# A change to a kernel

A Trainium2 kernel in Tile. Each change is traced through the code before it is run; then its result is given, and at the end why.

## The inputs

From the reference program:

~~~python
D_MODEL = 1024
BATCH = 1
SEQ = 512
DEPTH = 2
HG_HEADS = 4
HG_DK = 128
HG_DV = 128
HG_WIDTH = HG_HEADS * HG_DK
HG_CHUNK = 64
AT_HEADS = 8
AT_KV_HEADS = 2
AT_HEAD_DIM = 64
AT_WIDTH = AT_HEADS * AT_HEAD_DIM
AT_KV_WIDTH = AT_KV_HEADS * AT_HEAD_DIM
WINDOW = 128
ATT_BLOCK = 128
N_BRANCH = 2
D_FF = 2816
N_NORMS = 6
EPS = 1e-6
IN_SIZES = (HG_WIDTH, HG_WIDTH, HG_WIDTH, HG_WIDTH,
            AT_WIDTH, AT_KV_WIDTH, AT_KV_WIDTH, D_MODEL, D_MODEL)
D_IN = sum(IN_SIZES)
IN_SPLITS = tuple(int(v) for v in np.cumsum(IN_SIZES)[:-1])
D_BRANCH = 512
D_MIX = 3 * D_BRANCH
A_HEADS = 4
A_QK_DIM = 64
A_V_DIM = 2 * A_QK_DIM
A_QK_COLS = A_HEADS * 2 * A_QK_DIM
A_V_COLS = A_HEADS * A_V_DIM
B_HEADS = 4
B_QK_DIM = 64
B_V_DIM = 128
B_QK_COLS = B_HEADS * B_QK_DIM
B_V_COLS = B_HEADS * B_V_DIM
RET_CHUNK = 128
ROPE_BASE = 10000.0
C_GROUPS = 4
C_GROUP_DIM = D_BRANCH // C_GROUPS
POOL_WINDOWS = (2, 4, 8, 16)
NUM_BUCKETS = 32
MAX_DISTANCE = 128
Q_BLOCK = 128
def setup_inputs(seed=0):
    out = dict(first_inputs(seed))
    for name, value in second_inputs(seed + 1).items():
        if name != "x":
            out[name + "_2"] = value
    return out
def setup_inputs(seed=0):
    import zlib
    import numpy as np
    out = dict(_drawn_inputs(seed))
    spreads = {}
    factors = {'attn_sinks': 2.673, 'diff_subln_w_2': 5.914, 'pool_scale_2': 2.741, 'rel_bias_2': 5.241}
    for name, (base, spread) in spreads.items():
        noise = np.random.default_rng([zlib.crc32(name.encode()), seed]).standard_normal(out[name].shape)
        drawn = base * np.exp(spread * noise) if base else spread * noise
        out[name] = __import__('jax').numpy.asarray(drawn.astype(out[name].dtype))
    for name, factor in factors.items():
        out[name] = (out[name] * factor).astype(out[name].dtype)
    return out
~~~

## The kernel

This version passes the check below. Parts that the changes do not touch are left out, as marked.

~~~python
import itertools
import math
from contextlib import ExitStack
import numpy as np
import concourse.bass as bass
import concourse.bacc as bacc
import concourse.tile as tile
from concourse import mybir
from concourse.bass_utils import run_bass_kernel_spmd
from concourse.masks import make_identity
F32 = mybir.dt.float32
F32R = mybir.dt.float32r
AF = mybir.ActivationFunctionType
ALU = mybir.AluOpType
AX = mybir.AxisListType
PSUM = bass.MemoryType.PSUM
DRAM = bass.MemoryType.DRAM
P = 128
T = 512
NT = T // P
KT = 8
EPS = 1e-6
NEG = 1e30
class K:
    pass
def setup(tc, ctx, a):
# ... lines 27 to 30 left out
    k.cp = ctx.enter_context(tc.tile_pool(name="cp", bufs=1))
    k.xp = ctx.enter_context(tc.tile_pool(name="xp", bufs=8))
    k.wp = ctx.enter_context(tc.tile_pool(name="wp", bufs=3))
    k.rp = ctx.enter_context(tc.tile_pool(name="rp", bufs=2))
    k.ps = ctx.enter_context(tc.tile_pool(name="ps", bufs=1, space=PSUM))
    k.ident = k.cp.tile([P, P], F32, name="ident")
    make_identity(nc, k.ident)
    k.ones = k.cp.tile([P, 1], F32, name="ones")
    nc.gpsimd.memset(k.ones, 1.0)
    k.onesr = k.cp.tile([P, P], F32R, name="onesr")
    nc.scalar.copy(k.onesr, k.ones.to_broadcast([P, P]))
    k.eps = k.cp.tile([P, 1], F32, name="eps")
    nc.gpsimd.memset(k.eps, EPS)
    return k
def load_gains(k):
    nc, a = k.nc, k.a
    rows = k.rp.tile([P, T], F32, name="sq", tag="sq", bufs=1)[:, :P]
# ... lines 48 to 63 left out
    k.gT = k.cp.tile([P, P], F32, name="gT")
    nc.vector.tensor_copy(k.gT[:, :n], pt[:, :n])
    k.gTh = k.cp.tile([P, P], F32, name="gTh")
    nc.vector.tensor_scalar(k.gTh[:, :n], k.gT[:, :n], 0.5, None, op0=ALU.mult)
def gains(k, name, idx, n, half=False):
    c = k.gcol[name] + idx * n
    return (k.gTh if half else k.gT)[:, c : c + n]
BANKS = {"mm": 3, "d": 2, "s": 2, "sm": 1}
def bank(k, tag):
    return k.ps.tile([P, T], F32, name=tag, tag=tag, bufs=BANKS[tag])
def psa(k):
    return bank(k, "mm")
def mm3(nc, ps, lh, ll, rh, rl, start, stop):
    nc.tensor.matmul(ps, lh, rh, start=start, stop=False)
    nc.tensor.matmul(ps, lh, rl, start=False, stop=False)
    nc.tensor.matmul(ps, ll, rh, start=False, stop=stop)
def load(k, src, n, w=256):
    return loads(k, [(src, n, w)])[0]
def loads(k, blocks):
    raw = k.wp.tile([P, 2048], F32, name="raw", tag="raw")
    out, c = [], 0
    for src, n, w in blocks:
        v = raw[:, c : c + n * w].rearrange("p (k c) -> p k c", k=n)
        k.nc.sync.dma_start(v, src.rearrange("(k p) c -> p k c", p=P))
        out.append(v)
        c += n * w
    return out
def split(k, s, pool=None):
    n, w = s.shape[1], s.shape[2]
    size = n * w if pool else 1024
    pool = pool or k.wp
    wh = pool.tile([P, size], F32R, name="wh", tag="wh")
    wl = pool.tile([P, size], F32R, name="wl", tag="wl")
    wh = wh[:, : n * w].rearrange("p (k c) -> p k c", k=n)
    wl = wl[:, : n * w].rearrange("p (k c) -> p k c", k=n)
    k.nc.scalar.copy(wh, s)
    k.nsplit += 1
    eng = k.nc.gpsimd if k.pool_every and k.nsplit % k.pool_every == 0 else k.nc.vector
    eng.tensor_tensor(wl, s, wh.bitcast(F32), op=ALU.subtract)
    return wh, wl
def proj(k, ps, w, x, cols=slice(0, T), a=0, b=None):
    wh, wl = w
    xh, xl = x
    n = len(xh)
    for i in range(a, n if b is None else b):
        mm3(k.nc, ps[:, cols], wh[:, i], wl[:, i], xh[i][:, cols], xl[i][:, cols], i == 0, i == n - 1)
HALF = (slice(0, T // 2), slice(T // 2, T))
def tiles_of(k, wsrc, x, w=None):
    n = len(x[0])
    w = min(w or (512 if n == 4 else 256), wsrc.shape[1])
    for c0 in range(0, wsrc.shape[1], w):
        raw = load(k, wsrc[:, c0 : c0 + w], n, w)
        for m in range(w // P):
            ws = split(k, raw[:, :, m * P : (m + 1) * P])
            ps = psa(k)
            proj(k, ps, ws, x)
            yield ps
def pairs_of(k, *srcs):
    for c0 in range(0, srcs[0][0].shape[1], P):
        raws = loads(k, [(wsrc[:, c0 : c0 + P], len(x[0]), P) for wsrc, x in srcs])
        out = []
        for raw, (_, x) in zip(raws, srcs):
            ws = split(k, raw)
            ps = psa(k)
            proj(k, ps, ws, x)
            out.append(ps)
        yield out
def token_tiles(k, wsrc, x, step=None):
    nc = k.nc
    xh, xl = x
    k.pool_every = 1 if step is not None else k.pool_every
    raws = [load(k, wsrc[c * T : (c + 1) * T], 4, T) for c in range(2)]
    cut = lambda c: split(k, raws[c // 2][:, c % 2 * 2 : c % 2 * 2 + 2])
    ws = [None] * 4
    for order, js in (((0, 1, 2, 3), (0, 1)), ((1, 2, 3, 0), (2, 3))):
        ps = [psa(k) for _ in js]
        mark = k.tc.cur_priority
        for n, c in enumerate(order):
            if js[0] == 0 or n == 3:
                ws[c] = cut(c)
            for o, j in zip(ps, js):
                for i in range(2):
                    q = c * 2 + i
                    s = slice(j * P, (j + 1) * P)
                    mm3(nc, o, xh[q][:, s], xl[q][:, s], ws[c][0][:, i], ws[c][1][:, i],
                        n == 0 and i == 0, n == 3 and i == 1)
        if step is not None and js[0] == 0:
            step.part(1, mark)
        yield from zip(js, ps)
        if step is not None and js[0] == 0:
            k.pool_every = 0
            step.part(2)
def proj_halves(k, wsrc, x, take, step, between=None):
    n = len(x[0])
    w = 512 if n == 4 else 256
    per = w // P
    ws, pss = [], []
    with k.tc.tile_pool(name="ph", bufs=5) as p:
        for i in range(KT):
            if i % per == 0:
                raw = load(k, wsrc[:, i * P : i * P + w], n, w)
            ws.append(split(k, raw[:, :, i % per * P : (i % per + 1) * P], p if i > 2 else None))
            pss.append(psa(k))
            proj(k, pss[i], ws[i], x, HALF[0], 0, n - 1 if i < 2 else n)
            if i == 0:
                continue
            for j in (0, 1) if i == 1 else (i,):
                if i == 1:
                    proj(k, pss[j], ws[j], x, HALF[0], n - 1)
                take(0, j, pss[j][:, HALF[0]])
        mark = k.tc.cur_priority
        if between is not None:
            between()
        for i in range(KT):
            ps = psa(k)
            proj(k, ps, ws[i], x, HALF[1])
            take(1, i, ps[:, HALF[1]])
    if step is not None:
        step.part(0, mark)
class Step:
    def __init__(self, k, x32, gn, gc=None, y=None, pool=None):
        self.k, self.x32, self.gn, self.gc, self.y, self.pool = k, x32, gn, gc, y, pool
        self.mark = None
        t = lambda name, shape, **kw: k.rp.tile(shape, F32, name=name, tag=name, **kw)
        self.accs = [t("acc", [P, T]), t("acc", [P, T])] if gc is not None else [None, t("acc", [P, T])]
        self.seen = [[0, 0], [0, 0]]
        self.rs = t("rs", [P, NT])
        self.r = t("r", [P, T])
        if gn is not None:
            self.x = ([k.xp.tile([P, T], F32R, name="xh", tag="xh") for _ in range(KT)],
                      [k.xp.tile([P, T], F32R, name="xl", tag="xl") for _ in range(KT)])
    def square(self, which, th, src):
        nc = self.k.nc
        acc = self.accs[which][:, HALF[th]]
        n = self.seen[which][th]
        self.seen[which][th] = n + 1
        if n == 0:
            nc.scalar.activation(acc, src, AF.Square)
            return
        sq = self.k.rp.tile([P, T // 2], F32, name="sqh", tag="sqh", bufs=2)
        nc.scalar.activation(sq, src, AF.Square)
        nc.vector.tensor_tensor(acc, acc, sq, op=ALU.add)
    def rms(self, which, th, rs, spread=True):
        k, nc = self.k, self.k.nc
        acc = self.accs[which][:, HALF[th]]
        pb = bank(k, "d" if spread else "sm")
        ps = pb[:, T // 2 :]
        for j in range(2):
            js = slice(j * P, (j + 1) * P)
            nc.tensor.matmul(ps[:, j : j + 1], acc[:, js], k.ones[:, 0:1], start=True, stop=True)
        st = k.rp.tile([P, 2, 2], F32, name="st", tag="st")
        nc.scalar.activation(rs, ps[:, :2], AF.Sqrt, scale=1.0 / (KT * P), bias=k.eps[:, 0:1])
        nc.vector.tensor_scalar(st[:, 0], ps[:, :2], 1.0 / (KT * P), EPS, op0=ALU.mult, op1=ALU.add)
        nc.vector.reciprocal(rs, rs)
        nc.vector.tensor_tensor(st[:, 1], rs, rs, op=ALU.mult)
        nc.vector.scalar_tensor_tensor(st[:, 1], st[:, 1], -0.5, st[:, 0], op0=ALU.mult, op1=ALU.mult)
        nc.vector.scalar_tensor_tensor(rs, st[:, 1], 1.5, rs, op0=ALU.add, op1=ALU.mult)
        for j in range(2 if spread else 0):
            nc.tensor.matmul(pb[:, j * P : (j + 1) * P], rs[:, j : j + 1].to_broadcast([P, P]), k.ident,
                             start=True, stop=True)
        return pb[:, : T // 2]
    def part(self, n, mark=None):
        tc = self.k.tc
        if n == 0:
            self.rp = self.rms_y(0, mark)
            self.update(0)
        elif n == 1:
            self.rp = self.rms_y(1, mark)
            self.rms_x(0)
        else:
            self.update(1)
            self.rms_x(1)
            if self.pool is not None:
                self.pool.close()
    def rms_y(self, th, mark):
        tc = self.k.tc
        if self.gc is None:
            return None
        st = self.k.rp.tile([P, 2], F32, name="rsy", tag="rsy")
        with tc.high_priority(tc.cur_priority - (mark or tc.cur_priority)):
            return self.rms(0, th, st)
    def update(self, th):
        k, nc, hs, x32, gn = self.k, self.k.nc, HALF[th], self.x32, self.gn
        for i in range(KT):
            xi = x32[i][:, hs]
            if self.gc is not None:
                yi = self.y[i][:, hs]
                nc.vector.scalar_tensor_tensor(yi, yi, self.gc[:, i : i + 1], self.rp, op0=ALU.mult, op1=ALU.mult)
                nc.vector.tensor_tensor(xi, xi, yi, op=ALU.add)
            if gn is not None:
                hilo(k, self.x[0][i][:, hs], self.x[1][i][:, hs], xi, gn[:, i : i + 1])
    def rms_x(self, th):
        for i in range(KT):
            self.square(1, th, self.x32[i][:, HALF[th]])
        rb = self.rms(1, th, self.rs[:, th * 2 : th * 2 + 2])
        self.k.nc.scalar.copy(self.r[:, HALF[th]], rb)
def hilo(k, h, l, src, scale=None):
    nc = k.nc
    if scale is None:
        nc.scalar.copy(h, src)
        nc.vector.tensor_tensor(l, src, h.bitcast(F32), op=ALU.subtract)
    else:
        nc.scalar.activation(h, src, AF.Copy, scale=scale)
        nc.vector.scalar_tensor_tensor(l, src, scale, h.bitcast(F32), op0=ALU.mult, op1=ALU.subtract)
def load_x(k, x, gn):
    nc = k.nc
    x32 = [k.xp.tile([P, T], F32, name="x32", tag="x32") for _ in range(KT)]
    st = Step(k, x32, gn)
    with k.tc.tile_pool(name="xin", bufs=4) as xi:
        for th in range(2):
            xs = []
            for j in range(2):
                t = xi.tile([P, KT * P], F32, name="xin")
# ... lines 277 to 279 left out
            for i in range(KT):
                pt = bank(k, "s")
                for j in range(2):
                    nc.tensor.transpose(pt[:, j * P : (j + 1) * P], xs[j][:, i * P : (i + 1) * P], k.ident)
                nc.vector.tensor_copy(x32[i][:, HALF[th]], pt[:, : T // 2])
            if th == 0:
                st.part(0)
    return x32, st
FP = 1
def ffn_block(k, x32, st, l, wg, wu, wd, post, gn):
# ... lines 290 to 292 left out
    def weights(m0, n):
        for mp in range(m0, m0 + n, 2):
            raws = [load(k, s[:, mp * P : mp * P + 256], KT) for s in (wg, wu)]
            for m in range(2):
                for raw in raws:
                    yield raw[:, :, m * P : (m + 1) * P]
    def products(ws):
        for w in ws:
            ps = psa(k)
            proj(k, ps, split(k, w), x)
            yield ps
    ws = weights(0, 8)
    with k.tc.tile_pool(name="ea", bufs=2) as ea:
        k.pool_every = FP
        first = [(split(k, next(ws), ea if i < 2 else None), bank(k, t))
                 for i, t in enumerate(("mm", "mm", "mm", "s", "s"))]
        k.pool_every = 0
        for th in range(2):
            mark = k.tc.cur_priority
            for w, ps in first:
                proj(k, ps, w, x, HALF[th])
            if th == 0:
                st.part(1, mark)
# ... lines 316 to 318 left out
    with k.tc.tile_pool(name="ap", bufs=2) as ap:
        y = [None] * KT
        es = ExitStack()
        for ti, (m0, n) in enumerate([(0, 8), (8, 8), (16, 6)]):
            ah, al = [], []
            gen = products(weights(m0, n)) if ti else itertools.chain((ps for _, ps in first), products(ws))
            for psg, psu in zip(gen, gen):
                g1 = ap.tile([P, T], F32, name="g1", tag="g1", bufs=2)
                nc.vector.tensor_tensor(g1, psg, r, op=ALU.mult)
                nc.scalar.activation(g1, g1, AF.Silu)
                u1 = ap.tile([P, T], F32, name="u1", tag="u1", bufs=2)
                nc.vector.tensor_tensor(u1, psu, r, op=ALU.mult)
                nc.gpsimd.tensor_tensor(u1, u1, g1, op=ALU.mult)
                h = ap.tile([P, T], F32R, name="ah", tag="ah", bufs=8)
                lo = ap.tile([P, T], F32R, name="al", tag="al", bufs=8)
                hilo(k, h, lo, u1)
                ah.append(h)
                al.append(lo)
            wds = wd[m0 * P : (m0 + n) * P]
            if ti == 0:
                yp = es.enter_context(k.tc.tile_pool(name="y", bufs=KT, side="right"))
            if ti < 2:
                for i, ps in enumerate(tiles_of(k, wds, (ah, al))):
                    if ti == 0:
                        y[i] = yp.tile([P, T], F32, name="y")
                        nc.scalar.copy(y[i], ps)
                    else:
                        nc.vector.tensor_tensor(y[i], y[i], ps, op=ALU.add)
            else:
                out = Step(k, x32, gn, gains(k, "norm_gains", l * 6 + post, KT, half=True), y, es)
                def take(th, i, ps):
                    yi = y[i][:, HALF[th]]
                    nc.vector.tensor_tensor(yi, yi, ps, op=ALU.add)
                    out.square(0, th, yi)
                proj_halves(k, wds, (ah, al), take, out)
    return out
def gate2(k, tmp, ps, r):
    nc = k.nc
    t = tmp("gt")
    nc.vector.scalar_tensor_tensor(t, ps, 0.5, r, op0=ALU.mult, op1=ALU.mult)
    th = tmp("gth")
    nc.scalar.activation(th, t, AF.Tanh)
    return t, th
def head_norm(k, tmp, o):
    nc = k.nc
    sq = k.rp.tile([P, T], F32, name="sq", tag="sq", bufs=1)
    nc.scalar.activation(sq, o, AF.Square)
    h, l = tmp("hnh", F32R), tmp("hnl", F32R)
    hilo(k, h, l, sq)
    ps = bank(k, "d")
    nc.tensor.matmul(ps, k.onesr, h, start=True, stop=False)
    nc.tensor.matmul(ps, k.onesr, l, start=False, stop=True)
    nc.scalar.activation(sq, ps, AF.Ln, scale=1.0 / P, bias=k.eps[:, 0:1])
    nc.scalar.activation(sq, sq, AF.Exp, scale=-0.5)
    return sq
def silu_gate(k, tmp, ps, r):
    t, th = gate2(k, tmp, ps, r)
    k.nc.vector.scalar_tensor_tensor(t, th, 1.0, t, op0=ALU.add, op1=ALU.mult)
    return t
def gated_norm(k, tmp, po, gcol, ps, r, oh, ol):
    nc = k.nc
    t = silu_gate(k, tmp, ps, r)
    n = head_norm(k, tmp, po)
    nc.gpsimd.tensor_tensor(po, po, n, op=ALU.mult)
    if gcol is None:
        nc.gpsimd.tensor_tensor(po, po, t, op=ALU.mult)
    else:
        nc.vector.scalar_tensor_tensor(po, po, gcol, t, op0=ALU.mult, op1=ALU.mult)
    hilo(k, oh, ol, po)
def maker(pool, bufs):
    return lambda name, dt=F32: pool.tile([P, T], dt, name=name, tag="tmp" + ("r" if dt is F32R else ""), bufs=bufs)
def hgrn_consts():
    m = np.zeros((P, 9, P), np.float32)
    mask = np.zeros((P, 8, P), np.float32)
    u = np.arange(P)[:, None]
    c = np.arange(P)[None, :]
    for lev in range(7):
        b = P >> lev
        mid = (c // b) * b + b // 2
        left = c < mid
        m[:, lev] = np.where(left, (u > c) & (u < mid), (u >= mid) & (u <= c))
        mask[:, lev] = (u // b == c // b) & (u % b < b // 2) & (c % b >= b // 2)
    m[:, 7] = u <= c
    m[:, 8] = u > c
    mask[:, 7] = u == c
    return {"c_m": m.reshape(P, -1), "c_mask": mask.reshape(P, -1)}
def softplus_tail(k, t, src, bias=0.0):
    nc = k.nc
    if isinstance(bias, float):
        nc.scalar.activation(t, src, AF.Abs)
    else:
        nc.scalar.activation(t, src, AF.Identity, bias=bias)
        nc.scalar.activation(t, t, AF.Abs)
    nc.scalar.activation(t, t, AF.Exp, scale=-1.0)
    nc.scalar.activation(t, t, AF.Ln, bias=k.ones[:, 0:1])
    return t
EB = 3
HP = (3, 5)
HN = 0
HB, KB = 3, 3
def hgrn(k, st_, l, v, ox):
    nc, a, tc = k.nc, k.a, k.tc
    x, r, rs = st_.x, st_.r, st_.rs
    w = a["w_in"][l]
    with ExitStack() as st:
        p = st.enter_context(tc.tile_pool(name="hg", bufs=2))
        tmp = maker(p, 4)
        m = p.tile([P, 9 * P], F32R, name="cm", bufs=1)
        mk = p.tile([P, 8 * P], F32, name="cmk", bufs=1)
        for c0, c1 in ((8, 9), (0, 8)):
            cs = slice(c0 * P, c1 * P)
            nc.sync.dma_start(mk[:, : (c1 - c0) * P], a["c_m"][:, cs])
            nc.scalar.copy(m[:, cs], mk[:, : (c1 - c0) * P])
        nc.sync.dma_start(mk, a["c_mask"])
        if l > 0:
            lb = p.tile([P, 6, 4], F32, name="lb", bufs=1)
            c1, L, n1, lnlb, lnoml = (lb[:, i] for i in (0, 1, 2, 3, 4))
            src = a["hgrn_lower_bounds"].rearrange("l (h p) -> (l h) p", p=P)
            hb = p.tile([8, P], F32, name="hb", bufs=1)
            nc.sync.dma_start(hb, src)
            pt = bank(k, "sm")
            nc.tensor.transpose(pt[:, :8], hb, k.ident[:8, :8])
            nc.vector.tensor_copy(n1, pt[:, :4])
            nc.vector.tensor_tensor(c1, n1, pt[:, 4:8], op=ALU.subtract)
            nc.scalar.activation(L, c1, AF.Abs)
            nc.scalar.activation(L, L, AF.Exp, scale=-1.0)
            nc.scalar.activation(L, L, AF.Ln, bias=k.ones[:, 0:1])
            nc.vector.tensor_scalar(n1, c1, -1.0, None, op0=ALU.mult)
            for dst, s in ((lnoml, c1), (lnlb, n1)):
                nc.vector.scalar_tensor_tensor(dst, s, 0.0, L, op0=ALU.min, op1=ALU.subtract)
        gen = pairs_of(k, (w[:, 512:1024], x), (w[:, 0:512], x))
        heads = [None] * 4
        def prologue(h):
            pf, pq = next(gen)
            z = tmp("z")
            nc.vector.tensor_tensor(z, pf, r, op=ALU.mult)
            L = softplus_tail(k, tmp("L"), z)
            kT = p.tile([P, T], F32, name="kT", bufs=HB)
            nc.vector.scalar_tensor_tensor(kT, z, 0.0, L, op0=ALU.max, op1=ALU.add)
            if l > 0:
                nc.scalar.activation(kT, kT, AF.Exp, scale=-1.0, bias=lnoml[:, h : h + 1])
            else:
                nc.scalar.activation(kT, kT, AF.Exp, scale=-1.0)
            nc.vector.scalar_tensor_tensor(z, z, 0.0, L, op0=ALU.min, op1=ALU.subtract)
            if l > 0:
                L = softplus_tail(k, tmp("L"), z, c1[:, h : h + 1])
                nc.vector.tensor_scalar(z, z, c1[:, h : h + 1], 0.0, op0=ALU.add, op1=ALU.max)
                nc.vector.scalar_tensor_tensor(z, z, lnlb[:, h : h + 1], L, op0=ALU.add, op1=ALU.add)
            pt = bank(k, "sm")
            for c in range(NT):
                nc.tensor.transpose(pt[:, c * P : (c + 1) * P], z[:, c * P : (c + 1) * P], k.ident)
            gh = p.tile([P, T], F32R, name="gh")
            gl = p.tile([P, T], F32R, name="gl")
            hilo(k, gh, gl, pt)
            pt = bank(k, "sm")
            for c in range(NT - 1):
                cs = slice(c * P, (c + 1) * P)
                nc.tensor.matmul(pt[:, cs], gh[:, cs], m[:, 8 * P :], start=True, stop=False)
                nc.tensor.matmul(pt[:, cs], gl[:, cs], m[:, 8 * P :], start=False, stop=True)
            kdT = tmp("kdT")
            nc.scalar.activation(kdT[:, : 3 * P], pt[:, : 3 * P], AF.Exp)
            nc.vector.tensor_tensor(kdT[:, : 3 * P], kdT[:, : 3 * P], kT[:, : 3 * P], op=ALU.mult)
            pt = bank(k, "sm")
            for c in range(NT - 1):
                nc.tensor.transpose(pt[:, c * P : (c + 1) * P], kdT[:, c * P : (c + 1) * P], k.ident)
            kd = p.tile([P, 3 * P], F32, name="kd", bufs=KB)
            nc.scalar.copy(kd, pt[:, : 3 * P])
            t, th = gate2(k, tmp, pq, r)
            q = p.tile([P, T], F32, name="q", bufs=HB)
            nc.vector.scalar_tensor_tensor(q, th, 1.0, t, op0=ALU.add, op1=ALU.mult)
            heads[h] = (gh, gl, kT, kd, q)
        es, gends, states = {}, {}, {}
        def decays(h, g):
            gh, gl = heads[h][:2]
            e = p.tile([P, 8, 2, P], F32, name="e", bufs=EB)
            for c in range(2):
                cs = slice((g * 2 + c) * P, (g * 2 + c + 1) * P)
                for b in range(2):
                    ps = bank(k, "d")
                    nc.tensor.matmul(ps, gh[:, cs], m[:, b * T : (b + 1) * T], start=True, stop=False)
                    nc.tensor.matmul(ps, gl[:, cs], m[:, b * T : (b + 1) * T], start=False, stop=True)
                    nc.scalar.activation(e[:, b * 4 : b * 4 + 4, c], ps.rearrange("p (a b) -> p a b", a=4), AF.Exp)
            es[h, g] = e
        def scale(h, g):
            kT, kd, q = heads[h][2:]
            cs = slice(g * 2 * P, (g + 1) * 2 * P)
            e = es[h, g]
            gends[h, g] = p.tile([P, 2], F32, name="gend", bufs=3)
            nc.gpsimd.tensor_copy(gends[h, g], e[:, 7, :, P - 1])
            flat = lambda n: e[:, n].rearrange("p a b -> p (a b)")
            for n in range(7):
# ... lines 510 to 515 left out
        def scores(h, c):
# ... lines 517 to 519 left out
            sm = p.tile([P, 8, P], F32, name="scores")
# ... lines 521 to 535 left out
        def outputs(h, c):
# ... lines 537 to 544 left out
            if c < NT - 1:
                ps = bank(k, "sm")
                nc.tensor.matmul(ps[:, :P], kd[:, cs], v[c][:, hs], start=True, stop=True)
                ns = p.tile([P, P], F32, name="ns", bufs=3)
# ... lines 549 to 557 left out
        for i in range(len(units) + 3):
            for c in range(2):
                for u, f in ((at(i - 3), outputs), (at(i - 2), scores)):
                    if u:
                        f(u[0], u[1] * 2 + c)
            if i in HP and HN == 1:
                prologue(HP.index(i) + 2)
            if at(i - 1):
                scale(*at(i - 1))
            if i in HP and HN == 0:
                prologue(HP.index(i) + 2)
            if at(i):
                decays(*at(i))
def attn_consts():
    d = (np.arange(P)[:, None] + P - np.arange(2 * P)[None, :]).astype(np.float32)
    return {"c_dm": np.where((d >= 0) & (d < P), d, np.float32(NEG))}
def window_attention(k, x, rs, r, l, oh, ol):
    nc, a, tc = k.nc, k.a, k.tc
    w = a["w_in"][l]
    H = 64
    with ExitStack() as st:
        p = st.enter_context(tc.tile_pool(name="at", bufs=2))
        dm = p.tile([P, 2 * P], F32, name="dm", bufs=1)
        nc.sync.dma_start(dm, a["c_dm"])
        sink = p.tile([P, 8], F32, name="sink", bufs=1)
        src = a["attn_sinks"]
        nc.sync.dma_start(sink, bass.AP(src.tensor, src.offset + l * 8, [[0, P], [1, 8]]))
        v = p.tile([P, NT, P], F32, name="v", bufs=1)
        for ps in tiles_of(k, w[:, 2688:2816], x):
            t = p.tile([P, T], F32, name="tq", bufs=1)
# ... lines 588 to 593 left out
        for ps in tiles_of(k, w[:, 2560:2688], x):
            t = p.tile([P, T], F32, name="tq", bufs=1)
            nc.vector.tensor_tensor(t, ps, r, op=ALU.mult)
            for b in (0, 1):
                s = slice(b * H, b * H + H)
                o = slice(H - b * H, 2 * H - b * H)
                h_ = p.tile([P, T], F32R, name="kh", bufs=2)
                l_ = p.tile([P, T], F32R, name="kl", bufs=2)
# ... lines 602 to 608 left out
        for g in range(2):
            qs = []
            for i in range(2):
                t = p.tile([P, T], F32, name="tq", bufs=1)
                nc.vector.scalar_tensor_tensor(t, next(qgen), 0.125, r, op0=ALU.mult, op1=ALU.mult)
                for b in (0, 1):
                    s = slice(b * H, b * H + H)
                    o = slice(H - b * H, 2 * H - b * H)
                    qt = p.tile([P, T], F32R, name="qs", bufs=4)
# ... lines 618 to 620 left out
            for j in range(NT):
                k0 = 0 if j > 0 else P
                nk = 2 * P - k0
                s = p.tile([P, 4, 2 * P], F32, name="s")
# ... lines 625 to 636 left out
                sc = p.tile([P, 3, 4], F32, name="sc")
# ... lines 638 to 651 left out
                for b in blocks:
# ... lines 653 to 655 left out
                    th = p.tile([P, T], F32, name="pth", bufs=3)
# ... lines 657 to 664 left out
def branch_gate(k, tmp, wb, o, wg, x, r, m, parts=None):
    nc = k.nc
    for i, (pg, py) in enumerate(pairs_of(k, (wg, x), (wb, o))):
        t, th = gate2(k, tmp, pg, r)
        if parts is None:
            nc.vector.scalar_tensor_tensor(m[i], th, 1.0, py, op0=ALU.add, op1=ALU.mult)
        else:
            nc.vector.scalar_tensor_tensor(t, th, 1.0, py, op0=ALU.add, op1=ALU.mult)
            nc.vector.tensor_tensor(m[i], m[i], t, op=ALU.add)
            hilo(k, parts[0][i], parts[1][i], m[i], 0.5)
def mixer1(k, x32, st, l, gn):
# ... lines 676 to 679 left out
    with ExitStack() as es:
        parts = lambda t: [t[:, i] for i in range(4)]
        with tc.tile_pool(name="m1x", bufs=4) as px:
            v = []
            for j, ps in token_tiles(k, w[:, 1024:1536], x, st):
                t = px.tile([P, T], F32, name="v")
                nc.scalar.activation(t, ps, AF.Copy, scale=rs[:, j : j + 1])
                v.append(t)
            ox = [px.tile([P, T], F32, name="ox") for _ in range(4)]
            hgrn(k, st, l, v, ox)
            pm = ep.enter_context(tc.tile_pool(name="m1m", bufs=KT, side="right"))
            m = [pm.tile([P, T], F32, name="m") for _ in range(KT)]
            p = es.enter_context(tc.tile_pool(name="m1", bufs=1, side="right"))
            hh, hl, oh, ol = (p.tile([P, 4, T], F32R, name=n) for n in ("hh", "hl", "oh", "ol"))
            hg = gains(k, "hgrn_head_gain", l, 1)
            with tc.tile_pool(name="m1g", bufs=1) as pg:
# ... lines 696 to 698 left out
        pa = es.enter_context(tc.tile_pool(name="m1a", bufs=1, side="right"))
        tmp = maker(pa, 3)
        window_attention(k, x, rs, r, l, oh, ol)
        px = ep2.enter_context(tc.tile_pool(name="m1h", bufs=KT))
        mh = [px.tile([P, T], F32R, name="mh") for _ in range(KT)]
        ml = [px.tile([P, T], F32R, name="ml") for _ in range(KT)]
        branch_gate(k, tmp, a["w_branch_hgrn"][l], (parts(hh), parts(hl)), w[:, 2816:3840], x, r, m)
        branch_gate(k, tmp, a["w_branch_attn"][l], (parts(oh), parts(ol)), w[:, 3840:4864], x, r, m, (mh, ml))
    with ep2:
        st = Step(k, x32, gn, gains(k, "norm_gains", l * 6 + 3, KT), m, ep)
        def take(th, i, ps):
            yi = m[i][:, HALF[th]]
            nc.vector.tensor_copy(yi, ps)
            st.square(0, th, yi)
        proj_halves(k, a["w_out"][l], (mh, ml), take, st)
    return st
NB, HBUCK, MAXE, MAXD = 32, 16, 8, 128
SW = 896
POOLW = (2, 4, 8, 16)
# ... lines 718 to 740 left out
def bias_strips(k):
    nc, a, tc = k.nc, k.a, k.tc
    with tc.tile_pool(name="bs", bufs=1, side="right") as p:
        oneh = p.tile([NB, 1024], F32, name="oneh")
        nc.sync.dma_start(oneh, a["c_onehot"])
        rb = p.tile([NB, 4], F32, name="rb")
        nc.sync.dma_start(rb, a["rel_bias_2"])
        flip = p.tile([P, P], F32R, name="flip")
        flip32 = p.tile([P, P], F32, name="flip32")
        nc.sync.dma_start(flip32, a["c_flip"])
        nc.scalar.copy(flip, flip32)
        vec = p.tile([4, 1024], F32, name="vec")
# ... lines 753 to 756 left out
        vd = k.dram.tile([4, 1024], F32, name="vd")
        nc.sync.dma_start(vd, vec)
        out = k.dram.tile([4, P, SW], F32, name="strips")
        for h in range(4):
            hk = p.tile([P, SW], F32, name="hk", bufs=2)
            nc.sync.dma_start(hk, bass.AP(vd.tensor, vd.offset + h * 1024, [[1, P], [1, SW]]))
            hh = p.tile([P, SW], F32R, name="hh")
            hl = p.tile([P, SW], F32R, name="hl")
            hilo(k, hh, hl, hk)
            t = p.tile([P, SW], F32, name="strip", bufs=2)
# ... lines 767 to 774 left out
def branch_out(k, wo, o, x32):
    nc = k.nc
    for i, ps in enumerate(tiles_of(k, wo, o)):
        nc.vector.tensor_tensor(x32[i], x32[i], ps, op=ALU.add)
PDA, PRE = 3, 1
class Out:
    def __init__(self, pool):
        self.h = [pool.tile([P, T], F32R, name="oh", bufs=4) for _ in range(4)]
        self.l = [pool.tile([P, T], F32R, name="ol", bufs=4) for _ in range(4)]
def halves(b):
    return slice(b * 64, b * 64 + 64), slice(64 - b * 64, 128 - b * 64)
EBD = (3, 2)
KH, TH, PAF = 2, 2, 1
def diff_attention(k, x, r, l, strips, v, out, pooled, wo, x32):
    nc, a, tc = k.nc, k.a, k.tc
    w = a["w_in_2"][l]
    H = 64
    lam_init = 0.8 - 0.6 * math.exp(-0.3 * l)
    with ExitStack() as st:
        p = st.enter_context(tc.tile_pool(name="da", bufs=2))
        tmp = maker(p, 2)
        dl = p.tile([P, T], F32, name="tq", bufs=1)[:, : 4 * H].rearrange("p (a b) -> p a b", a=4)
        src = a["diff_lambda_2"]
        nc.sync.dma_start(dl, bass.AP(src.tensor, src.offset + l * 4 * H, [[0, P], [H, 4], [1, H]]))
        lam = p.tile([P, 4], F32, name="lam", bufs=1)
# ... lines 800 to 804 left out
        gcol = p.tile([P, 1], F32, name="gcol", bufs=1)
# ... lines 806 to 809 left out
        def prologue(h):
            strip = p.tile([P, SW], F32, name="strip")
# ... lines 812 to 814 left out
            t = p.tile([P, T], F32, name="tq", bufs=1)
            nc.vector.scalar_tensor_tensor(t, pq, 0.125, r, op0=ALU.mult, op1=ALU.mult)
            for b in (0, 1):
                s, o = halves(b)
                qt = p.tile([P, T], F32R, name="qs", bufs=4)
# ... lines 820 to 822 left out
            t = p.tile([P, T], F32, name="tq", bufs=1)
            nc.vector.tensor_tensor(t, pk, r, op=ALU.mult)
            for b in (0, 1):
                s, o = halves(b)
                h_ = p.tile([P, T], F32R, name="kh", bufs=KH)
                l_ = p.tile([P, T], F32R, name="kl", bufs=KH)
# ... lines 829 to 836 left out
        def scores(h, j):
            strip, qs, kh, kl = heads[h]
            sc = p.tile([P, 4], F32, name="sc", bufs=4)
            es = []
            c0 = 384 - j * P
            for b in range(2):
# ... lines 843 to 845 left out
                e = p.tile([P, T], F32, name="e%d" % b, bufs=EBD[b])
# ... lines 847 to 857 left out
        def transposes(h, j):
            if j == 0:
                probs[h] = p.tile([P, NT, T], F32, name="th", bufs=TH)
# ... lines 861 to 864 left out
            js = slice(j * P, (j + 1) * P)
            nc.scalar.copy(th[:, :, js], pt.rearrange("p (a b) -> p a b", a=NT))
            if j == NT - 1:
                po = bank(k, "sm")
                for i in range(NT):
                    nc.tensor.matmul(po, v[:, i, h * P : (h + 1) * P], th[:, i], start=i == 0, stop=i == NT - 1)
                o = p.tile([P, T], F32, name="o", bufs=1)
                nc.scalar.copy(o, po)
                gated_norm(k, tmp, o, gcol, next(gate), r, out.h[h], out.l[h])
        prologue(0)
        units = [(h, j) for h in range(4) for j in range(NT)]
        for i in range(len(units) + 1):
            if i > 0:
                transposes(*units[i - 1])
            if i < 12 and i % 4 == PDA and not PAF:
                prologue(i // 4 + 1)
            if i < len(units):
                scores(*units[i])
            if i < 12 and i % 4 == PDA and PAF:
                prologue(i // 4 + 1)
        mh, ml = [], []
        for g in range(4):
            h = p.tile([P, T], F32R, name="qs", bufs=4)
            lo = p.tile([P, T], F32R, name="kh" if g < 2 else "kl", bufs=KH)
            hilo(k, h, lo, pooled[g])
            mh.append(h)
            ml.append(lo)
        branch_out(k, wo, (mh, ml), x32)
def retention(k, x, rs, r, l, out, filler):
    nc, a, tc = k.nc, k.a, k.tc
    w = a["w_in_2"][l]
    with ExitStack() as st:
        p = st.enter_context(tc.tile_pool(name="re", bufs=2))
        def tmp(name, dt=F32):
            return p.tile([P, T], dt, name=name, tag=name if dt is F32R else "tmp", bufs=1 if dt is F32R else 2)
        cos = p.tile([P, T], F32, name="cos", bufs=1)
        sin = p.tile([P, T], F32, name="sin", bufs=1)
        swap = p.tile([P, P], F32, name="swap", bufs=1)
        rel = p.tile([P, SW], F32, name="rel", bufs=1)
        lg = p.tile([P, 8], F32, name="lg", bufs=1)
        src = a["ret_decay_logit_2"]
        nc.sync.dma_start(lg, bass.AP(src.tensor, src.offset + l * 8, [[0, P], [1, 8]]))
        nc.sync.dma_start(rel, a["c_rel"])
        nc.sync.dma_start(cos, a["c_cos"])
        nc.sync.dma_start(sin, a["c_sin"])
        nc.sync.dma_start(swap, a["c_swap"])
        tail = softplus_tail(k, p.tile([P, 8], F32, name="lgt", bufs=1), lg)
        nc.vector.scalar_tensor_tensor(lg, lg, 0.0, tail, op0=ALU.min, op1=ALU.subtract)
        nc.vector.tensor_scalar(lg[:, 4:8], lg[:, 4:8], -1.0, None, op0=ALU.mult)
        v = p.tile([P, NT, T], F32, name="v", bufs=1)
        gate = tiles_of(k, w[:, 3072:3584], x, P)
        gen = pairs_of(k, (w[:, 2048:2304], x), (w[:, 2304:2560], x))
        heads = [None] * 4
        rot = []
        def prologue(h):
            if h % 2 == 0:
                rot.clear()
                for pt, sc in zip(next(gen), (1.0, 0.125)):
                    t = p.tile([P, T], F32, name="t")
                    nc.vector.scalar_tensor_tensor(t, pt, sc, r, op0=ALU.mult, op1=ALU.mult)
                    ps = bank(k, "d")
                    nc.tensor.matmul(ps, swap, t, start=True, stop=True)
                    t2 = p.tile([P, T], F32, name="t2", bufs=1)
                    nc.vector.tensor_tensor(t2, ps, sin, op=ALU.mult)
                    nc.gpsimd.tensor_tensor(t, t, cos, op=ALU.mult)
                    nc.vector.tensor_tensor(t, t, t2, op=ALU.add)
                    rot.append(t)
            s, o = halves(h % 2)
            ks = p.tile([P, T], F32R, name="ks")
            qh = p.tile([P, T], F32R, name="qh")
            ql = p.tile([P, T], F32R, name="ql")
            nc.scalar.copy(ks[s], rot[1][s])
            nc.vector.tensor_tensor(ks[o], rot[1][s], ks[s].bitcast(F32), op=ALU.subtract)
            nc.scalar.copy(qh[s], rot[0][s])
            nc.scalar.copy(qh[o], rot[0][s])
            nc.vector.tensor_tensor(ql[s], rot[0][s], qh[s].bitcast(F32), op=ALU.subtract)
            nc.scalar.copy(ql[o], ql[s].bitcast(F32))
            d = p.tile([P, SW], F32, name="d")
            nc.scalar.activation(d, rel, AF.Copy, scale=lg[:, 4 + h : 5 + h])
            nc.vector.scalar_tensor_tensor(d, rel, lg[:, h : h + 1], d, op0=ALU.mult, op1=ALU.min)
            nc.scalar.activation(d, d, AF.Exp)
            heads[h] = (ks, qh, ql, d)
        wts, pos = {}, {}
        def scores(h, i):
            ks, qh, ql, d = heads[h]
            ps = bank(k, "s")
            nc.tensor.matmul(ps, ks[:, i * P : (i + 1) * P], qh, start=True, stop=False)
            nc.tensor.matmul(ps, ks[:, i * P : (i + 1) * P], ql, start=False, stop=True)
            c0 = 384 - i * P
            t = p.tile([P, T], F32, name="wt", bufs=3)
            nc.vector.tensor_tensor(t, ps, d[:, c0 : c0 + T], op=ALU.mult)
            wts[h, i] = t
        def values(h, i):
            if i == 0:
                pos[h] = bank(k, "sm")
            nc.tensor.matmul(pos[h], v[:, i, h * P : (h + 1) * P], wts[h, i], start=i == 0, stop=i == NT - 1)
            if i == NT - 1:
                t = p.tile([P, T], F32, name="o", bufs=1)
                nc.scalar.copy(t, pos[h])
                gated_norm(k, tmp, t, None, next(gate), r, out.h[h], out.l[h])
        prologue(0)
        for j, ps in token_tiles(k, w[:, 2560:3072], x):
            nc.scalar.activation(v[:, j], ps, AF.Copy, scale=rs[:, j : j + 1])
        units = [(h, i) for h in range(4) for i in range(NT)]
        for i in range(len(units) + 1):
            if i > 0:
                values(*units[i - 1])
            if i < 12 and i % 4 == PRE:
                prologue(i // 4 + 1)
            if i < len(units):
                scores(*units[i])
        filler()
def pooling(k, x, r, l, out):
    nc, a, tc = k.nc, k.a, k.tc
    w = a["w_in_2"][l]
    PAD = 16
    with ExitStack() as st:
        p = st.enter_context(tc.tile_pool(name="po", bufs=2))
        tmp = maker(p, 3)
        pw = p.tile([P, 4, P], F32, name="pw", bufs=1)
        nc.sync.dma_start(pw, a["pool_w_2"][l].rearrange("g p d -> p g d"))
        pwh = p.tile([P, 4, P], F32R, name="pwh", bufs=1)
        pwl = p.tile([P, 4, P], F32R, name="pwl", bufs=1)
        hilo(k, pwh, pwl, pw)
        pscale = gains(k, "pool_scale_2", l, 4)
        for g, (pu, pg) in enumerate(pairs_of(k, (w[:, 3584:4096], x), (w[:, 4096:4608], x))):
            v = POOLW[g]
            cnt = p.tile([P, T], F32, name="cnt")
            src = a["c_cnt"]
            nc.sync.dma_start(cnt, bass.AP(src.tensor, src.offset + g * T, [[0, P], [1, T]]))
            u = p.tile([P, T + 2 * PAD], F32, name="u")
            nc.gpsimd.memset(u[:, :PAD], 0.0)
            nc.gpsimd.memset(u[:, T + PAD :], 0.0)
            nc.vector.tensor_tensor(u[:, PAD : PAD + T], pu, r, op=ALU.mult)
            cur, n, width = u, 1, T + 2 * PAD
            while n < v:
                nx = p.tile([P, T + 2 * PAD], F32, name="pa")
                width -= n
                nc.vector.tensor_tensor(nx[:, :width], cur[:, :width], cur[:, n : n + width], op=ALU.add)
                cur, n = nx, 2 * n
            s0 = PAD - v // 2
            t = tmp("pt")
            nc.vector.tensor_tensor(t, cur[:, s0 : s0 + T], cnt, op=ALU.mult)
            nc.vector.tensor_tensor(t, t, u[:, PAD : PAD + T], op=ALU.subtract)
            h_ = p.tile([P, T], F32R, name="ph")
            l_ = p.tile([P, T], F32R, name="pl")
            hilo(k, h_, l_, t)
            ps = bank(k, "s")
            mm3(nc, ps, pwh[:, g], pwl[:, g], h_, l_, True, True)
            gt = silu_gate(k, tmp, pg, r)
            nc.vector.scalar_tensor_tensor(out[g], ps, pscale[:, g : g + 1], gt, op0=ALU.mult, op1=ALU.mult)
def mixer2(k, x32, st, l, gn, strips):
    nc, tc, wo = k.nc, k.tc, k.a["w_out_2"][l]
    x, r, rs = st.x, st.r, st.rs
    with tc.tile_pool(name="o0", bufs=4) as p0:
        oa = Out(p0)
        with tc.tile_pool(name="o1", bufs=4) as p1:
            v = p1.tile([P, NT, T], F32, name="v", bufs=1)
            for j, ps in token_tiles(k, k.a["w_in_2"][l][:, 1024:1536], x, st):
                nc.scalar.activation(v[:, j], ps, AF.Copy, scale=rs[:, j : j + 1])
            pooled = [p1.tile([P, T], F32, name="pooled") for _ in range(4)]
            pooling(k, x, r, l, pooled)
            k.pool_every = 2
            diff_attention(k, x, r, l, strips, v, oa, pooled, wo[1024:1536], x32)
            k.pool_every = 0
        with tc.tile_pool(name="o2", bufs=4, side="right") as p1:
            ob = Out(p1)
            retention(k, x, rs, r, l, ob, lambda: branch_out(k, wo[0:512], (oa.h, oa.l), x32))
            if gn is None:
                final(k, x32, wo[512:1024], (ob.h, ob.l))
                return None
            st = Step(k, x32, gn)
            def take(th, i, ps):
                xi = x32[i][:, HALF[th]]
                nc.vector.tensor_tensor(xi, xi, ps, op=ALU.add)
            proj_halves(k, wo[512:1024], (ob.h, ob.l), take, st)
    return st
def final(k, x32, wsrc, x):
    nc = k.nc
    with k.tc.tile_pool(name="fin", bufs=4) as p:
        rows = p.tile([KT, P], F32, name="rows", bufs=1)
        nc.sync.dma_start(rows, k.a["final_norm_w_2"].rearrange("(k p) -> k p", p=P))
        pt = bank(k, "sm")
        nc.tensor.transpose(pt[:, :KT], rows, k.ident[:KT, :KT])
        fw = p.tile([P, KT], F32, name="fw", bufs=1)
        nc.vector.tensor_copy(fw, pt[:, :KT])
        st = Step(k, x32, None)
        banks = [None, None]
        def take(th, i, ps):
            if banks[th] is None:
                banks[th] = [[bank(k, t) for t in "ds"] for _ in range(2)]
            xi = x32[i][:, HALF[th]]
            nc.vector.tensor_tensor(xi, xi, ps, op=ALU.add)
            st.square(1, th, xi)
            t = p.tile([P, T // 2], F32, name="xw")
            nc.scalar.activation(t, xi, AF.Copy, scale=fw[:, i : i + 1])
            for j in range(2):
                nc.tensor.transpose(banks[th][j][i // 4][:, i % 4 * P : (i % 4 + 1) * P], t[:, j * P : (j + 1) * P], k.ident)
        def finish(th):
            rs = st.rs[:, th * 2 : th * 2 + 2]
            st.rms(1, th, rs, False)
            for j in range(2):
                for b in range(2):
                    o = p.tile([P, T], F32, name="o")
# ... lines 1069 to 1077 left out
def consts():
    return {**hgrn_consts(), **attn_consts(), **mixer2_consts()}
def build(tc, a, out):
    with ExitStack() as ctx:
        k = setup(tc, ctx, a)
        k.strips, k.dram = None, ctx.enter_context(tc.tile_pool(name="dr", bufs=1, space=DRAM))
# ... lines 1084 to 1095 left out
def kernel(**inputs):
# ... lines 1097 to 1100 left out
    for name, v in arrs.items():
        arrays[f"in_{name}"] = v
        aps[name] = nc.dram_tensor(f"in_{name}", v.shape, mybir.dt.from_np(v.dtype), kind="ExternalInput").ap()
    aps["x"] = aps["x"].rearrange("b s d -> (b s) d")
    out = nc.dram_tensor("out_0", (1, T, KT * P), F32, kind="ExternalOutput").ap()
# ... lines 1106 to 1110 left out
~~~

## The check

Each version is built for the chip and then run in the instruction-level simulator with its race detector on. The run must end, and the outputs must be finite and agree with the reference within bounds. A version can fail by a data race, a semaphore race, a deadlock, NaN or inf, wrong values, a read of memory that it has not written, or a refusal by the build. The simulator fills memory that was never written with NaN and refuses most reads of bytes that still belong to an earlier tile. Tile gives a tile its slot at its first write; tiles of one tag take their slots in the order in which the code first writes them, while other ready work may be reordered; a deadlock over slots is found when the kernel is built.

## Change 1, to the kernel above

~~~diff
--- before.py
+++ after.py
@@ -164,11 +164,11 @@
                 raw = load(k, wsrc[:, i * P : i * P + w], n, w)
             ws.append(split(k, raw[:, :, i % per * P : (i % per + 1) * P], p if i > 2 else None))
             pss.append(psa(k))
-            proj(k, pss[i], ws[i], x, HALF[0], 0, n - 1 if i < 2 else n)
-            if i == 0:
+            proj(k, pss[i], ws[i], x, HALF[0], 0, n - 1 if i < 3 else n)
+            if i < 2:
                 continue
-            for j in (0, 1) if i == 1 else (i,):
-                if i == 1:
+            for j in (0, 1, 2) if i == 2 else (i,):
+                if i == 2:
                     proj(k, pss[j], ws[j], x, HALF[0], n - 1)
                 take(0, j, pss[j][:, HALF[0]])
         mark = k.tc.cur_priority
@@ -955,7 +955,7 @@
             nc.vector.tensor_tensor(t, ps, d[:, c0 : c0 + T], op=ALU.mult)
             wts[h, i] = t
         def values(h, i):
-            if i == 0:
+            if i < 2:
                 pos[h] = bank(k, "sm")
             nc.tensor.matmul(pos[h], v[:, i, h * P : (h + 1) * P], wts[h, i], start=i == 0, stop=i == NT - 1)
             if i == NT - 1:
~~~

### Trace

1. Hunk 1 (`proj_halves`): for i < 3 rather than i < 2 the first-half product stops one contraction tile short. The finishing `proj(..., n - 1)` and `take` for j = 0, 1, 2 now sit at i = 2. It touches the "mm" tag (3 PSUM banks), tags "wh"/"wl", and the order of `take`. Hunk 2 (`retention.values`): `pos[h] = bank(k, "sm")` now runs at i = 0 and at i = 1. It touches the "sm" tag, which has one bank.

2. Does hunk 1 hold more "mm" banks than exist? `BANKS = {"mm": 3, ...}`. Trips i = 0, 1, 2 take three tiles, none released before i = 2. At i = 2 all three are finished and taken, and only i = 3 asks for a fourth. Nothing between requests "mm": `take` uses rp tiles, and in `final` the "d" and "s" tags. Three fit three, and the earlier holders (products, gates) come first in the code and are drained by work that does not depend on these banks.

3. Are the accumulation flags of hunk 1 sound? With n = 6 (last ffn part), i = 0 runs contraction tiles 0..4, with start at 0 and no stop. At i = 2 the call with a = 5 runs tile 5: start False, stop True. With n = 4 (mixer2) the split is 0..2 and 3, and with n = 8 it is 0..6 and 7. Each j has its own bank, so, as the Trainium skill's PSUM page has it, a `first_mm` clears bits only in its own bank and cannot disturb another open group. For i = 3 to 7 the range is the full n, and each is taken at once. Every (0, j) is taken exactly once, in order 0, 1, 2, ..., 7, so `square` still sees n == 0 first.

4. Do the weights survive? `split(..., p if i > 2 else None)` puts i = 0, 1, 2 in the three wp slots of "wh" and "wl", and i = 3..7 in the five ph slots. All eight stay until the second half. The delayed tile-2 product reads `ws[2]`, which is still held. `raw` has three slots and is consumed by `split` before reuse. Hunk 1 closes here.

5. Hunk 2, by hand for h = 0. Trip i = 1 of the unit loop calls `values(0, 0)`: tile A of "sm", matmul with start True, stop False. `prologue(1)` follows at i == `PRE`, using "d", and `scores(0, 1)` uses "s". Trip i = 2 calls `values(0, 1)`: `pos[0]` becomes a new tile B, and the matmul runs with `start=i == 0`, which is False. Trips for i = 2 and 3 add to B, and `nc.scalar.copy(t, pos[h])` reads B. The same happens for h = 1, 2, 3.

6. Who writes B's bytes, under B, before its first accumulation? No one: the only start True matmul went to A, and A is never read. Its last access is that single matmul, so its release follows at once and there is no deadlock over the one slot.

7. Could the values still be right? `BANKS["sm"]` is 1, so B takes A's physical bank. Between them no other "sm" tile is first written: `prologue` and `head_norm` use "d", the gate uses "mm". The PSUM page says that a matmul without `first_mm` adds where the bit is set, and A's matmul set the bits over all 512 columns. On bare hardware the sum of i = 0 and i = 1 would therefore come out intact, and wrong values or NaN do not follow. TensorE matmuls finish in program order, so no race arises either.

8. Does the check allow it? The accumulation at i = 1 is a read of the bank, since its set bits make it add to what is there. Those bytes were last written through A, and B owns the slot without having written it. The check refuses most reads of bytes that still belong to an earlier tile. Whether the simulator applies ownership to the implicit read of an accumulating matmul, or only to explicit operands, is not printed; the Trainium skill does not say. The stated rule and the followed written-bits together point to a refusal at the first `values(0, 1)`.

9. Weighing: hunk 1 is sound. Hunk 2 splits one accumulation group over two tiles of a one-slot tag; the access is the same on every schedule. A refusal for stale bytes is the expected first failure. The remaining doubt is that the shared bank carries the right partial sum, so a check blind to the implicit read would let the version through.

Verdict before the run: it reads memory that it has not written, or goes out of bounds (chance of passing: 27 in 100).

### Result

The version read memory that it had not written, or went out of bounds.

~~~text
RuntimeError: Attempt to read data for psum tensor sm_20681 (id: 896) accessed memory that's potentially conflicting with
  - sm_20661 (line 73, 
~~~

## Trying a fix

Steps 5, 6 and 8 found this fault. The message's psum tensor `sm_20681` is likely the tile B that `if i < 2:` takes at i = 1, read by the accumulating matmul, and `sm_20661` the earlier tile A in the one "sm" slot; the message is cut after "line 73, ", inside `bank`. The group needs one tile, taken where start is True.

~~~diff
--- before.py
+++ after.py
@@ -956,5 +956,5 @@
             wts[h, i] = t
         def values(h, i):
-            if i < 2:
+            if i == 0:
                 pos[h] = bank(k, "sm")
             nc.tensor.matmul(pos[h], v[:, i, h * P : (h + 1) * P], wts[h, i], start=i == 0, stop=i == NT - 1)
~~~

With one "sm" tile per head, the start True matmul, the three that add to it and the final copy all use the same bank, as in the version that passed. Hunk 1 stays. It holds three "mm" banks of three and three "wh" and "wl" slots of three until i = 2, and only i = 3 asks for a fourth bank. The remaining risk is a fault in hunk 1 that the first message hid; none shows in the code. Chance of passing: 93 in 100.

The patched version passed the check.

The pass confirms that one "sm" tile per head cures the fault. The patch gives up only the second hunk; the first, kept whole, passed as the only change left, though not on a chip. The forecast's slots "until i = 2" is false for "wh" and "wl": those weights are held until the second half, and only the "mm" banks are let go at i = 2.

## Why change 1 failed

The deciding rule is the check's, on bytes that belong to an earlier tile. Before the change `if i == 0:` paired each tile request with the start matmul.

Only the checker objects; a chip (not run) should not. With one "sm" bank, the failing and the patched version make the same matmuls into the same bank, so the patch mends the tile ownership that the check follows and not a result on the chip. The Trainium skill's PSUM page has the bits belong to physical PSUM, and a matmul without `first_mm` add where they are set. No printed line writes another "sm" tile between, so the sum would stay intact.

The trace in hindsight. The verdict before the run was right, and for the right cause. Step 6 decided it, with step 8. Step 5 is false on one side point: `prologue(1)` takes no "d" bank, because only even heads enter `if h % 2 == 0:`; the verdict does not rest on it. Recounted: three "mm" tiles against three banks; the last contraction tile is 5, 3 or 7 for n = 6, 4 or 8; eight weight pairs sit in three wp and five ph slots. Step 8 left open whether ownership applies to the implicit read of an accumulating matmul; the message shows that it does, since the only explicit read, `nc.scalar.copy(t, pos[h])`, comes after the matmuls at i = 1 to 3 have written tile B. Step 7's intact sum stands on the PSUM page and is not run. The failing run ended before its outputs could be compared, so it does not clear hunk 1; the patched version keeps that hunk and passed, which bears out steps 2 to 4.

To carry over. When a change moves the allocation of a PSUM tile inside an accumulation loop, check that the bytes of each new tile are written under that tile, as by a start matmul, before any matmul adds to them. The same physical bank with the right sum in it does not satisfy the checker's tile ownership.
